# A change to a kernel

A Trainium2 kernel in raw Bass. Each change is traced through the code before it is run; then its result is given, and at the end why.

## The inputs

From the reference program:

~~~python
D_MODEL = 1024
BATCH = 1
SEQ = 512
DEPTH = 2
N_MIXERS = 3
N_HEADS = 8
HEAD_DIM = 128
WIDTH = N_HEADS * HEAD_DIM
ROPE_THETA = 10000.0
NORM_EPS = 1e-6
Q_BLOCK = 128
MOBA_BLOCK = 256
MOBA_TOPK = 3
MOBA_Q_CHUNK = 8
DIFF_SUB_DIM = HEAD_DIM // 2
DIFF_LAMBDA_STD = 0.1
kernel_name = "hybrid_moba_fox_diffattn_gated"
_drawn_inputs = setup_inputs
def setup_inputs(seed: int = 0) -> dict:
    key = jax.random.key(seed)
    ks = jax.random.split(key, 20)
    na, nbl, nc = _layers_of(0), _layers_of(1), _layers_of(2)
    f32 = jnp.float32
    w_in_scale = D_MODEL ** -0.5
    w_out_scale = WIDTH ** -0.5
    def gain(k, shape):
        return 1.0 + 0.02 * jax.random.normal(k, shape, f32)
    return {
        "x": jax.random.normal(ks[0], (BATCH, SEQ, D_MODEL), f32),
        "norm_g": gain(ks[1], (DEPTH, D_MODEL)),
        "w_out": jax.random.normal(ks[2], (DEPTH, WIDTH, D_MODEL), f32) * w_out_scale,
        "a_w_in": jax.random.normal(ks[3], (na, D_MODEL, 4 * WIDTH), f32) * w_in_scale,
        "a_q_norm": gain(ks[4], (na, HEAD_DIM)),
        "a_k_norm": gain(ks[5], (na, HEAD_DIM)),
        "b_w_in": jax.random.normal(ks[6], (nbl, D_MODEL, 4 * WIDTH + N_HEADS), f32) * w_in_scale,
        "b_f_bias": jax.random.uniform(ks[7], (nbl, N_HEADS), f32, minval=1.0, maxval=4.0),
        "b_q_norm": gain(ks[8], (nbl, HEAD_DIM)),
        "b_k_norm": gain(ks[9], (nbl, HEAD_DIM)),
        "c_w_in": jax.random.normal(ks[10], (nc, D_MODEL, 4 * WIDTH), f32) * w_in_scale,
        "c_q_norm": gain(ks[11], (nc, DIFF_SUB_DIM)),
        "c_k_norm": gain(ks[12], (nc, DIFF_SUB_DIM)),
        "c_lambda_q1": DIFF_LAMBDA_STD * jax.random.normal(ks[13], (nc, DIFF_SUB_DIM), f32),
        "c_lambda_k1": DIFF_LAMBDA_STD * jax.random.normal(ks[14], (nc, DIFF_SUB_DIM), f32),
        "c_lambda_q2": DIFF_LAMBDA_STD * jax.random.normal(ks[15], (nc, DIFF_SUB_DIM), f32),
        "c_lambda_k2": DIFF_LAMBDA_STD * jax.random.normal(ks[16], (nc, DIFF_SUB_DIM), f32),
        "c_subln": gain(ks[17], (nc, HEAD_DIM)),
    }
def setup_inputs(seed=0):
    import zlib
    import numpy as np
    out = dict(_drawn_inputs(seed))
    spreads = {}
    factors = {'norm_g': 5.593, 'a_q_norm': 8.0, 'a_k_norm': 8.0, 'b_q_norm': 8.0, 'b_k_norm': 8.0}
    for name, (base, spread) in spreads.items():
        noise = np.random.default_rng([zlib.crc32(name.encode()), seed]).standard_normal(out[name].shape)
        drawn = base * np.exp(spread * noise) if base else spread * noise
        out[name] = __import__('jax').numpy.asarray(drawn.astype(out[name].dtype))
    for name, factor in factors.items():
        out[name] = (out[name] * factor).astype(out[name].dtype)
    return out
~~~

## The kernel

This version passes the check below. Parts that the changes do not touch are left out, as marked.

~~~python
from contextlib import ExitStack
import concourse.bass as bass
import concourse.mybir as mybir
P = 128
SEQ = 512
DM = 1024
HEADS = 8
LAYERS = 2
TILES = SEQ // P
KC = DM // P
CH = 4 * P
OUT_CHUNKS = DM // CH
# ... lines 13 to 17 left out
SCALE = float(P) ** -0.5
# ... lines 19 to 23 left out
F32R = mybir.dt.float32r
BF16 = mybir.dt.bfloat16
ALU = mybir.AluOpType
ACT = mybir.ActivationFunctionType
AX = mybir.AxisListType
S_AT = {3: (3, 0), 2: (4, 0), 1: (5, 0), 0: (5, 256)}
T_ORDER = (3, 2, 1, 0)
PT_AT = {0: (3, 0), 1: (4, 0), 2: (5, 0), 3: (5, 256)}
# ... lines 32 to 39 stand in the diff
def build_trunk(nc, x, norm_g, w_out, a_w_in, a_q_norm, a_k_norm, b_w_in, b_f_bias, b_q_norm,
                b_k_norm, rope_cos, rope_sin, out):
    with ExitStack() as ctx:
        def sb(name, shape, dt=F32):
            return ctx.enter_context(nc.sbuf_tensor(name, shape, dt))
        def sem(name):
            return ctx.enter_context(nc.semaphore(name))
        xs = sb("xs", [P, TILES, DM])
        hT_hi = sb("hT_hi", [P, KC, SEQ], F32R)
        hT_lo = sb("hT_lo", [P, KC, SEQ], F32R)
        w_raw = sb("w_raw", [P, RAW, CH])
        w_hi = sb("w_hi", [P, 2, KC, CH], F32R)
        w_lo = sb("w_lo", [P, 2, KC, CH], F32R)
        with nc.sbuf_tensor("first_raw", [P, KC, CH], F32) as first_raw, \
             nc.sbuf_tensor("wf_raw", [P, KC, HEADS], F32) as wf_raw, \
             nc.sbuf_tensor("gains", [P, 2, P], F32) as gains:
            pass
        yT_hi = sb("yT_hi", [P, HEADS, SEQ], F32R)
        yT_lo = sb("yT_lo", [P, HEADS, SEQ], F32R)
# ... lines 59 to 67 left out
        gz = sb("gz", [P, 2, SEQ])
        cos_t = sb("cos_t", [P, TILES, 2, P])
        sin_t = sb("sin_t", [P, TILES, 2, P])
        ident = sb("ident", [P, P])
        gain_col = sb("gain_col", [P, KC])
# ... lines 73 to 76 left out
        junk = sb("junk", [P, 2, P], BF16)
        wf = sb("wf", [P, KC, LO_ROW + HEADS], F32R)
# ... lines 79 to 85 left out
        eps = sb("eps", [P, 2])
# ... lines 87 to 96 left out
        tables_in = sem("tables_in")
        x_half = [sem(f"x_half{n}") for n in range(2)]
        gain_turned = sem("gain_turned")
        gain_set = sem("gain_set")
        rawsq_set = sem("rawsq_set")
        rawms_set = sem("rawms_set")
        rawrs_set = sem("rawrs_set")
        epsraw_set = sem("epsraw_set")
# ... lines 105 to 110 stand in the diff
        qk_gain_in = sem("qk_gain_in")
        first_in = [sem(f"first_in{k}") for k in range(KC)]
        raw_in = [sem(f"raw_in{n}") for n in range(RAW)]
        out_saved = sem("out_saved")
        const_steps = sem("const_steps")
        consts_set = sem("consts_set")
        tables_set = sem("tables_set")
        ones_set = sem("ones_set")
        whi_set = sem("whi_set")
        wlo_set = sem("wlo_set")
        wlo_odd = sem("wlo_odd")
# ... lines 122 to 149 left out
        yhi_set = sem("yhi_set")
        ylo_set = sem("ylo_set")
# ... lines 152 to 165 left out
        def wait(eng, s, n):
            if not isinstance(n, int) or n > 0:
                eng.wait_ge(s, n)
        def f32(ap):
            return ap.bitcast(F32)
        def bcast(ap, n):
            return ap.unsqueeze(1).broadcast_to([ap.shape[0], n, ap.shape[1]])
        def qkv_bank(layer, h, t):
            return (0, 1, 3, 4)[t] if layer == 0 and isinstance(h, int) and h == 0 else t % 2
        def raw_chunk(j, k):
            if isinstance(j, int) and j < 2:
# ... lines 177 to 186 left out
        sin_flat = sin_t[:, :, :, :].rearrange("p a b n -> p (a b n)")
        cos_flat = cos_t[:, :, :, :].rearrange("p a b n -> p (a b n)")
# ... lines 189 to 216 left out
        def _(sp):
            w_in = (a_w_in, b_w_in)
            def load_job(layer, h, src_of, bias=False, ks=range(KC)):
                j = JOBS * layer + h
                for k in ks:
                    sp.wait_ge(wlo_set, KC * j + k - RAW + 1)
# ... lines 223 to 225 left out
            def load_chunk(dst, src, loaded):
                if len(src.shape) == 3:
                    dst = dst.rearrange("p (g n) -> p g n", n=P)
                sp.dma_start(dst, src).then_inc(loaded, 16)
            def load_first(ks):
                for k in ks:
                    load_chunk(first_raw[:, k, :], head_src(0, 0)(k), first_in[k])
            def head_src(layer, h):
                def src(k):
                    rows = w_in[layer][0, k * P:(k + 1) * P, 0:4 * DM].rearrange("p (g n) -> p g n", g=4)
                    return rows[:, :, bass.ds(h * P, P)]
                return src
            def out_src(layer, c):
                return lambda k: w_out[layer, k * P:(k + 1) * P, c * CH:(c + 1) * CH]
            def load_x(t):
                sp.dma_start(xs[:, t, :], x[0, t * P:(t + 1) * P, :]).then_inc(x_in[t], 16)
# ... lines 242 to 251 stand in the diff
                sp.dma_start(r_row[:, :], r_rows.rearrange("p t -> (p t)").partition_broadcast(P)).then_inc(r_in, 16)
            def load_tables():
                for m in range(2):
                    sp.dma_start(gains[:, m, :], (a_q_norm, a_k_norm)[m][0].partition_broadcast(P)).then_inc(tables_in, 16)
                sp.dma_start(cos_t[:, :, 1, :], rope_cos.rearrange("(t p) n -> p t n", p=P)).then_inc(tables_in, 16)
                sp.dma_start(sin_t[:, :, 1, :], rope_sin.rearrange("(t p) n -> p t n", p=P)).then_inc(tables_in, 16)
            def load_forget():
                sp.dma_start(wf_raw[:, :, :], b_w_in[0, :, 4 * DM:].rearrange("(k p) n -> p k n", p=P)).then_inc(small_in, 16)
                sp.dma_start(fbias[:, :], b_f_bias[0].rearrange("(h o) -> h o", o=1)).then_inc(small_in, 16)
# ... lines 261 to 275 stand in the diff
                sp.dma_start(c_row, c_rows[bass.ds(h, 1), :].rearrange("o n -> (o n)").partition_broadcast(P)).then_inc(c_in, 16)
            for layer in range(LAYERS):
                if layer == 1:
                    load_job(layer, 0, head_src(layer, 0), ks=range(RAW, KC))
                    load_job(layer, 1, head_src(layer, 1))
                    sp.wait_ge(f_step, 4)
                    sp.dma_start(c_rows, f_all).then_inc(c_stored, 16)
                    sp.wait_ge(c_stored, 16)
                    load_c(0)
                with sp.Fori(2, HEADS) as h:
# ... lines 286 to 288 left out
                if layer + 1 < LAYERS:
                    load_job(layer + 1, 0, head_src(layer + 1, 0), ks=range(RAW))
                    sp.wait_ge(ylo_set, HEADS * (layer + 1))
                    sp.dma_start(gz[:, :, :].rearrange("p a n -> p (a n)"),
                                 norm_g[layer + 1].partition_broadcast(P)).then_inc(gain_in[layer + 1], 16)
                    sp.dma_start(cos_t[:, 0, 0, :], b_q_norm[0].partition_broadcast(P)).then_inc(qk_gain_in, 16)
                    sp.dma_start(cos_t[:, 0, 1, :], b_k_norm[0].partition_broadcast(P)).then_inc(qk_gain_in, 16)
            for n, (_, t, cols) in enumerate(out_parts):
                sp.wait_ge(x_added, TILES * OUT_CHUNKS * (LAYERS - 1) + n + 1)
                sp.dma_start(out[0, t * P:(t + 1) * P, cols], xs[:, t, cols]).then_inc(out_saved, 16)
            sp.wait_ge(out_saved, 16 * len(out_parts))
        @block.tensor
        def _(pe):
# ... lines 302 to 311 left out
            def turn_gain():
                pe.wait_ge(gain_in[0], 16)
                pe.transpose(banks[:, GAIN_BANK, 0:KC], gz[0:KC, 0, 0:P], ident[0:KC, 0:KC]).then_inc(gain_turned, 1)
            def turn_hidden(layer, t):
                for half in range(2):
                    turn_half(layer, t, half)
            def turn_half(layer, t, half):
                if unscaled(layer, t):
                    buf = xs[:, t, :]
                    pe.wait_ge(x_half[half] if t == 0 else x_in[t], 16)
                else:
                    buf = normed(layer, t)
                    pe.wait_ge(xn_set, 2 * scaled_count(layer, t) - 1 + half)
                if layer:
                    wait(pe, hTlo_set, 2 * (t - 1) + half + 1 if t else 0)
                    wait(pe, rawlo_set, 0 if t else KC * TILES)
                else:
                    wait(pe, rawlo_set, (KC * (t - 1) if t == 3 else 0) + 4 * half + 4 if t > 1 else 0)
                for k in range(4):
                    c = half * 4 + k
                    dst = banks[:, turn_bank(layer, t) + half, k * P:(k + 1) * P] if layer else turned(t, c)
                    mm = pe.transpose(dst, buf[:, c * P:(c + 1) * P], ident[:, :])
                mm.then_inc(hT_turned, 1)
            def qkv_part(layer, h, slot, t, ks):
                for k in ks:
                    if isinstance(h, int) and h == 0:
                        if layer == 0:
                            pe.wait_ge(rawlo_set, KC * t + k + 1)
                        elif k % 4 == 0:
                            pe.wait_ge(hTlo_set, 2 * t + k // 4 + 1)
                    mm = three(banks[:, qkv_bank(layer, h, t), 0:3 * P],
                               [((hT_hi[:, k, t * P:(t + 1) * P], hT_lo[:, k, t * P:(t + 1) * P]),
                                 (w_hi[:, slot, k, 0:3 * P], w_lo[:, slot, k, 0:3 * P]))], k == 0, k == KC - 1)
                if k == KC - 1:
                    mm.then_inc(a_done, 1)
            def qkv(layer, h, slot, t):
                a = TILES * (HEADS * layer + h) + t
                wait(pe, qkn_set, a - 1)
                if isinstance(a, int) and a == TILES:
                    for k in range(KC):
                        first_w(1, k)
                        qkv_part(layer, h, slot, t, (k,))
                    return
                if t == 0:
                    pe.wait_ge(wlo_set, KC * (JOBS * layer + h + 1))
                qkv_part(layer, h, slot, t, range(KC))
            def first_w(j, k):
                if k in DVE_FIRST:
                    pe.wait_ge(wlo_odd, len(DVE_FIRST) * j + DVE_FIRST.index(k) + 1)
                else:
                    pe.wait_ge(wlo_set, KC * j + sum(by for n, by in POOL_FIRST.items() if n <= k))
            def zproj(layer, h, slot):
                g = HEADS * layer + h
                wait(pe, gate_set, g)
                mm = three(banks[:, Z_BANK, :],
                           [((w_hi[:, slot, k, 3 * P:], w_lo[:, slot, k, 3 * P:]),
                             (hT_hi[:, k, :], hT_lo[:, k, :])) for k in range(KC)], True, True)
# ... lines 369 to 414 left out
            def project(layer, c, t, ks, first, last):
                mm = three(banks[:, unit_bank(c, t), :],
                           [((yT_hi[:, k, t * P:(t + 1) * P], yT_lo[:, k, t * P:(t + 1) * P]),
# ... lines 418 to 420 left out
            def project_part(bank, t, cols):
                w = slice(cols.start - CH, cols.stop - CH)
                mm = three(banks[:, bank, 0:w.stop - w.start],
                           [((yT_hi[:, k, t * P:(t + 1) * P], yT_lo[:, k, t * P:(t + 1) * P]),
                             (w_hi[:, 1, k, w], w_lo[:, 1, k, w])) for k in range(HEADS)], True, True)
                mm.then_inc(o_done, 1)
            def forget():
# ... lines 428 to 430 left out
                for k in range(KC):
                    pe.matmul(banks[0:LO_ROW + HEADS, FORGET_BANK, :], wf[:, k, :], hT_hi[:, k, :], start=k == 0, stop=False)
                    mm = pe.matmul(banks[0:LO_ROW + HEADS, FORGET_BANK, :], wf[:, k, :], hT_lo[:, k, :],
                                   start=False, stop=k == KC - 1)
                mm.then_inc(f_done, 1)
            def first(layer):
                if layer == 0:
                    pe.wait_ge(consts_set, 1)
# ... lines 439 to 453 stand in the diff
                        qkv_part(layer, 0, 0, 1, (k,))
                    qkv_part(layer, 0, 0, 2, range(4))
                    turn_hidden(layer, 3)
                    qkv_part(layer, 0, 0, 2, range(4, KC))
                    qkv_part(layer, 0, 0, 3, range(KC))
                else:
                    qkv(layer, 0, 0, 0)
# ... lines 461 to 477 left out
            def last(layer):
# ... lines 479 to 481 left out
                pe.wait_ge(wlo_set, KC * (JOBS * layer + HEADS + 1))
                pe.wait_ge(ylo_set, g - 2)
# ... lines 484 to 488 left out
                pe.wait_ge(ylo_set, g - 1)
# ... lines 490 to 498 left out
                pe.wait_ge(wlo_set, KC * (JOBS * layer + HEADS + 2))
                project(layer, 1, 0, range(5), True, False)
                pe.wait_ge(ylo_set, g)
# ... lines 502 to 516 left out
        def _(act):
            def split_w(layer, h, slot, ks):
                j = JOBS * layer + h
                for k in ks:
                    if k == 0:
                        if isinstance(h, int) and h < 2:
                            wait(act, o_done, TILES * (OUT_CHUNKS * (layer - 1) + h + 1))
                        else:
                            wait(act, z_done, HEADS * layer + h - 1)
                    raw = raw_chunk(j, k)
                    if isinstance(j, int) and j == 0:
                        act.wait_ge(first_in[k], 16)
                    elif isinstance(j, int) and j == 1:
                        act.wait_ge(first_in[k - RAW] if k >= RAW else raw_in[k], 32 if k >= RAW else 16)
                    else:
                        act.wait_ge(raw_in[k % RAW], 16 * (2 * (j - 1) + k // RAW))
                    act.activation(w_hi[:, slot, k, :], raw, ACT.Copy).then_inc(whi_set, 1)
            def square_x(layer, t):
                if layer == 1:
                    act.wait_ge(x_added, TILES * OUT_CHUNKS * layer - TILES + t + 1)
                elif t == 0:
                    for half in range(2):
                        act.wait_ge(x_half[half], 16)
# ... lines 540 to 547 left out
                else:
                    act.activation(hT_hi[:, :, t * P:(t + 1) * P], xs[:, t, :].rearrange("p (k n) -> p k n", k=KC),
                                   ACT.Square, scale=DM ** -0.5, accum_out=ssx[:, t, 0:1]).then_inc(xsq_set, 1)
            def split_hidden(layer, t):
                for half in range(2):
                    split_half(layer, t, half)
            def split_half(layer, t, half):
                n = TILES * layer + t
                act.wait_ge(hT_turned, 2 * n + half + 1)
                if layer == 0:
                    for c in range(4):
                        k = 4 * half + c
                        act.activation(hT_hi[:, k, t * P:(t + 1) * P],
                                       turned(t, k), ACT.Copy, scale=gain_col[:, k:k + 1]).then_inc(rawhi_set, 1)
                    return
                act.activation(hT_hi[:, 4 * half:4 * half + 4, t * P:(t + 1) * P],
                               banks[:, turn_bank(layer, t) + half, :].rearrange("p (k n) -> p k n", k=4),
                               ACT.Copy).then_inc(hThi_set, 1)
            def read_qkv(layer, h, s, t):
# ... lines 567 to 570 left out
                for m in range(2):
                    sq = act.activation(junk[:, m, :], banks[:, qkv_bank(layer, h, t), m * P:(m + 1) * P],
                                        ACT.Square, scale=SCALE, accum_out=ssq[:, t % 2, m:m + 1])
                sq.then_inc(ssq_set, 1)
                v = banks[:, qkv_bank(layer, h, t), 2 * P:3 * P]
                if unscaled(layer, t):
                    if isinstance(h, int) and h == 0:
                        act.wait_ge(rawrs_set, t + 1)
                    act.activation(v_hi[:, s, t, :], v, ACT.Copy, scale=r_raw[:, t:t + 1]).then_inc(vhi_set, 1)
                else:
                    act.activation(v_hi[:, s, t, :], v, ACT.Copy).then_inc(vhi_set, 1)
            def split_qk(layer, h):
                g = HEADS * layer + h
                for m in range(2):
                    act.wait_ge(qk_turned, g + 1)
                    act.activation(qkT_hi[:, m, :], banks[:, QT_BANK + m, :], ACT.Copy).then_inc(qkThi_set, 1)
# ... lines 587 to 593 left out
            def split_probs(layer, h):
                g = HEADS * layer + h
                for n, js in enumerate(PT_GROUPS):
                    w = sum(SEQ - j * P for j in js)
                    c = PT_COL[js[0]]
                    act.wait_ge(p_turned, 3 * g + n + 1)
                    act.activation(pT_hi[:, c:c + w], banks[:, PT_AT[js[0]][0], 0:w], ACT.Copy).then_inc(pThi_set, 1)
            def normalise(layer, h):
                g = HEADS * layer + h
                for n, t in enumerate(T_ORDER):
                    p = probs[:, P_COL[t]:P_COL[t] + P * (t + 1)]
                    act.wait_ge(rinv_set, TILES * g + n + 1)
                    act.activation(p, p, ACT.Copy, scale=rinv[:, t:t + 1]).then_inc(probs_set, 1)
            def split_y(layer, h):
                g = HEADS * layer + h
                act.wait_ge(y_gated, g + 1)
                act.activation(yT_hi[:, bass.ds(h, 1), :].rearrange("p a n -> p (a n)"), gz[:, 1, :],
                               ACT.Copy).then_inc(yhi_set, 1)
            def exp_z(layer, h):
                g = HEADS * layer + h
                act.wait_ge(z_done if layer else zr_set, g + 1)
                wait(act, gate_set, g)
                act.activation(gz[:, 0, :], banks[:, Z_BANK, :], ACT.Exp, scale=-1.0).then_inc(ez_set, 1)
                act.wait_ge(ez_set, g + 1)
                act.activation(gz[:, 0, :], gz[:, 0, :], ACT.Copy, bias=1.0).then_inc(ez1_set, 1)
# ... lines 619 to 644 stand in the diff
                    act.activation(wf[:, :, 0:HEADS], wf_raw[:, :, :], ACT.Copy).then_inc(wf_split, 1)
                else:
                    read_qkv(layer, 0, 0, 0)
                    split_hidden(layer, TILES - 1)
                    split_w(layer, 1, 1, (0, 1))
                    read_qkv(layer, 0, 0, 1)
                    split_w(layer, 1, 1, (2, 3))
                    act.wait_ge(f_done, 1)
                    act.activation(f_lo, banks[LO_ROW:LO_ROW + HEADS, FORGET_BANK, :], ACT.Copy).then_inc(f_act, 1)
# ... lines 654 to 658 left out
                    split_w(layer, 1, 1, (4, 5))
                    read_qkv(layer, 0, 0, 3)
                split_w(layer, 1, 1, (6, 7))
                if layer == 1:
                    exp_z(layer, 0)
            def begin(layer, h):
                split_qk(layer, h)
                if not isinstance(h, int) or h > 0:
                    split_y(layer, h - 1)
            def period(layer, h, s):
# ... lines 669 to 673 left out
                split_w(layer, h + 2, s, (0,))
                read_qkv(layer, h + 1, 1 - s, 1)
                split_w(layer, h + 2, s, (1,))
# ... lines 677 to 679 left out
                split_w(layer, h + 2, s, (2,))
                normalise(layer, h)
                split_w(layer, h + 2, s, (3,))
                read_qkv(layer, h + 1, 1 - s, 2)
                split_w(layer, h + 2, s, (4, 5))
                read_qkv(layer, h + 1, 1 - s, 3)
                split_probs(layer, h)
                split_w(layer, h + 2, s, (6, 7))
                if layer == 1:
                    exp_z(layer, h + 1)
            def last(layer):
# ... lines 691 to 694 left out
                split_w(layer, h + 2, 1, (0, 1, 2, 3))
                exps(layer, h)
                normalise(layer, h)
                split_w(layer, h + 2, 1, (4, 5))
                split_probs(layer, h)
                split_w(layer, h + 2, 1, (6, 7))
                split_y(layer, h)
                if layer + 1 < LAYERS:
                    split_w(layer + 1, 0, 0, range(RAW - 1))
                    for t in range(TILES):
                        square_x(layer + 1, t)
                        if t >= 1:
                            split_hidden(layer + 1, t - 1)
                        split_w(layer + 1, 0, 0, NEXT_W[t])
# ... lines 709 to 711 left out
        def _(dve):
            def save_gain():
                dve.wait_ge(gain_turned, 1)
                dve.tensor_copy(gain_col[:, :], banks[:, GAIN_BANK, 0:KC]).then_inc(gain_set, 1)
            def norm_x(layer, t):
                for half in range(2):
                    norm_half(layer, t, half)
            def norm_half(layer, t, half):
                n = TILES * layer + t
                buf = normed(layer, t)
                cols = slice(half * DM // 2, (half + 1) * DM // 2)
                dve.wait_ge(xrs_set, scaled_count(layer, t))
                if layer == 0:
                    dve.tensor_scalar(buf[:, cols], xs[:, t, cols], ssx[:, t, 1:2], None, ALU.mult).then_inc(xn_set, 1)
# ... lines 726 to 728 left out
                dve.scalar_tensor_tensor(out=buf[:, cols], in0=xs[:, t, cols], scalar=ssx[:, t, 1:2],
                                         in1=gz[:, half, :], op0=ALU.mult, op1=ALU.mult).then_inc(xn_set, 1)
            def split_hidden(layer, t):
                for half in range(2):
                    split_half(layer, t, half)
            def split_half(layer, t, half):
                if layer == 0:
                    for c in range(4):
                        k = 4 * half + c
                        together = 4 if t else 2
                        if k % together == 0:
                            dve.wait_ge(rawhi_set, KC * t + k + together)
                        dve.scalar_tensor_tensor(out=hT_lo[:, k, t * P:(t + 1) * P],
                                                 in0=turned(t, k),
                                                 scalar=gain_col[:, k:k + 1], in1=f32(hT_hi[:, k, t * P:(t + 1) * P]),
                                                 op0=ALU.mult, op1=ALU.subtract).then_inc(rawlo_set, 1)
                    return
                dve.wait_ge(hThi_set, 2 * t + half + 1)
                dst = slice(4 * half, 4 * half + 4), slice(t * P, (t + 1) * P)
                dve.tensor_tensor(hT_lo[:, dst[0], dst[1]],
                                  banks[:, turn_bank(layer, t) + half, :].rearrange("p (k n) -> p k n", k=4),
                                  f32(hT_hi[:, dst[0], dst[1]]), ALU.subtract).then_inc(hTlo_set, 1)
            def split_first_w(j, ks):
                for k in ks:
# ... lines 753 to 761 stand in the diff
                v = banks[:, qkv_bank(layer, h, t), 2 * P:3 * P]
                if unscaled(layer, t):
                    dve.scalar_tensor_tensor(out=v_lo[:, s, t, :], in0=v, scalar=r_raw[:, t:t + 1], in1=f32(v_hi[:, s, t, :]),
                                             op0=ALU.mult, op1=ALU.subtract).then_inc(vlo_set, 1)
                else:
                    dve.tensor_tensor(v_lo[:, s, t, :], v, f32(v_hi[:, s, t, :]), ALU.subtract).then_inc(vlo_set, 1)
            def scale_z(layer, h):
                if isinstance(h, int) and h == 0:
# ... lines 770 to 772 left out
                dve.tensor_tensor(part, part, r_row[:, :].rearrange("p (n t) -> p t n", t=UNSCALED), ALU.mult).then_inc(zr_set, 1)
            def norm_qk(layer, h, t):
# ... lines 775 to 777 left out
                if layer == 1:
                    for m in range(2):
                        last = dve.scalar_tensor_tensor(out=qkn[:, t, m, :], in0=banks[:, qkv_bank(layer, h, t), m * P:(m + 1) * P],
                                                        scalar=rstd[:, t % 2, m:m + 1], in1=cos_t[:, 0, m, :],
                                                        op0=ALU.mult, op1=ALU.mult)
                    last.then_inc(qkn_set, 1)
                    return
                for m in range(2):
                    swapped = banks[:, qkv_bank(layer, h, t), m * P:(m + 1) * P].rearrange("p (a n) -> p a n", a=2)[:, ::-1, :]
                    dve.scalar_tensor_tensor(out=rot[:, t % 2, m].rearrange("p (a n) -> p a n", a=2), in0=swapped,
                                             scalar=rstd[:, t % 2, m:m + 1],
                                             in1=sin_t[:, t, m].rearrange("p (a n) -> p a n", a=2),
                                             op0=ALU.mult, op1=ALU.mult).then_inc(rot_set, 1)
                dve.wait_ge(rot_set, 4 * a + 2)
                for m in range(2):
                    part = banks[:, qkv_bank(layer, h, t), m * P:(m + 1) * P]
                    dve.scalar_tensor_tensor(out=part, in0=part, scalar=rstd[:, t % 2, m:m + 1], in1=cos_t[:, t, m],
                                             op0=ALU.mult, op1=ALU.mult).then_inc(rot_set, 1)
# ... lines 796 to 807 left out
            def split_qk(layer, h):
                g = HEADS * layer + h
                for m in range(2):
                    dve.wait_ge(qkThi_set, 2 * g + m + 1)
                    dve.tensor_tensor(qkT_lo[:, m, :], banks[:, QT_BANK + m, :], f32(qkT_hi[:, m, :]),
                                      ALU.subtract).then_inc(qkTlo_set, 1)
            def maxima(layer, h):
                g = HEADS * layer + h
                if isinstance(g, int) and g == 0:
# ... lines 817 to 836 left out
            def split_probs(layer, h):
                g = HEADS * layer + h
                for n, js in enumerate(PT_GROUPS):
                    w = sum(SEQ - j * P for j in js)
                    c = PT_COL[js[0]]
                    dve.wait_ge(pThi_set, 3 * g + n + 1)
                    dve.tensor_tensor(pT_lo[:, c:c + w], banks[:, PT_AT[js[0]][0], 0:w], f32(pT_hi[:, c:c + w]),
                                      ALU.subtract).then_inc(pTlo_set, 1)
            def gate_y(layer, h):
# ... lines 846 to 848 left out
                dve.tensor_tensor(gz[:, 1, :], banks[:, Y_BANK, :], gz[:, 1, :], ALU.mult).then_inc(y_gated, 1)
            def low_y(layer, h):
                g = HEADS * layer + h
                dve.wait_ge(yhi_set, g + 1)
                row = bass.ds(h, 1)
                dve.tensor_tensor(yT_lo[:, row, :].rearrange("p a n -> p (a n)"), gz[:, 1, :],
                                  f32(yT_hi[:, row, :].rearrange("p a n -> p (a n)")),
                                  ALU.subtract).then_inc(ylo_set, 1)
            def silu_part(layer, h, n):
                g = HEADS * layer + h
                part = gz[:, 0, n * P:(n + 1) * P]
# ... lines 860 to 862 left out
                if n == 3:
                    dve.wait_ge(ez1_set, 5 * g + 5)
                    wait(dve, ylo_set, g)
                    dve.tensor_tensor(gz[:, 1, :], banks[:, Z_BANK, :], gz[:, 0, :], ALU.mult).then_inc(gate_set, 1)
# ... lines 867 to 876 left out
            def forget_logits():
# ... lines 878 to 881 left out
                dve.scalar_tensor_tensor(out=f_exp, in0=f_all, scalar=-1.0, in1=f_all, op0=ALU.mult,
                                         op1=ALU.max).then_inc(f_step, 1)
            def cumulate():
                dve.wait_ge(f_act, 3)
                dve.scalar_tensor_tensor(out=f_lo, in0=f_all, scalar=0.0, in1=f_exp, op0=ALU.min,
                                         op1=ALU.subtract).then_inc(f_step, 1)
                dve.wait_ge(f_step, 3)
                dve.wait_ge(ones_set, 1)
                dve.tensor_tensor_scan(f_all, ones, f_lo, 0.0, ALU.mult, ALU.subtract).then_inc(f_step, 1)
            def first(layer):
# ... lines 892 to 914 stand in the diff
                else:
                    dve.wait_ge(qk_gain_in, 32)
                    dve.tensor_scalar(cos_t[:, 0, 0, :], cos_t[:, 0, 0, :], SCALE, None, ALU.mult).then_inc(tables_set, 1)
                    dve.wait_ge(tables_set, 3)
                    split_v(layer, 0, 0, 0)
                    split_hidden(layer, TILES - 1)
                    norm_qk(layer, 0, 0)
# ... lines 922 to 930 left out
            def begin(layer, h):
                if not isinstance(h, int) or h > 0:
                    gate_y(layer, h - 1)
                split_qk(layer, h)
            def late_y(layer, h):
                if not isinstance(h, int) or h > 0:
                    low_y(layer, h - 1)
            def period(layer, h, s):
                begin(layer, h)
                split_v(layer, h + 1, 1 - s, 0)
                norm_qk(layer, h + 1, 0)
                maxima(layer, h)
                if layer == 0:
                    scale_z(layer, h)
# ... lines 945 to 958 stand in the diff
                begin(layer, h)
                if layer == 0:
                    scale_z(layer, h)
                late_y(layer, h)
                for n in range(2):
                    silu_part(layer, h, n)
                maxima(layer, h)
# ... lines 966 to 968 left out
                split_probs(layer, h)
                gate_y(layer, h)
                low_y(layer, h)
# ... lines 972 to 975 left out
                for u in range(TILES * OUT_CHUNKS):
                    add_unit(layer, u)
                    t = u - TILES
                    if t >= 0:
                        norm_x(layer + 1, t)
                        if t >= 1:
                            split_hidden(layer + 1, t - 1)
# ... lines 983 to 985 left out
        def _(pool):
            def split_w(layer, h, slot, ks, by=1):
                j = JOBS * layer + h
                for k in ks:
                    wait(pool, whi_set, KC * j + k + 1)
                    raw = raw_chunk(j, k)
                    pool.tensor_tensor(w_lo[:, slot, k, :], raw, f32(w_hi[:, slot, k, :]),
                                       ALU.subtract).then_inc(wlo_set, by)
            def rstd_x(layer, t):
# ... lines 995 to 1000 left out
                pool.tensor_tensor(msx[:, t:t + 1], ssx[:, t, 0:1], eps[:, 0:1], ALU.add).then_inc(added, 1)
# ... lines 1002 to 1004 left out
                if unscaled(layer, t):
                    pool.tensor_tensor(eps_raw[:, t, :], msx[:, t:t + 1].broadcast_to([P, 2]), eps[:, :],
                                       ALU.mult).then_inc(epsraw_set, 1)
            def rstd_qk(layer, h, t):
# ... lines 1009 to 1011 left out
                if isinstance(h, int) and h == 0 and unscaled(layer, t):
                    pool.wait_ge(epsraw_set, t + 1)
                least = eps_raw[:, t, :] if unscaled(layer, t) else eps[:, :]
# ... lines 1015 to 1020 left out
            pool.memset(eps[:, :], EPS)
            pool.memset(power[:, :], -0.5).then_inc(const_steps, 1)
            pool.wait_ge(const_steps, 1)
            pool.affine_select(out=ident[:, :], in_=ident[:, :], compare_op=ALU.not_equal, fill=1.0, base=0,
                               pattern=[[-1, P]], channel_multiplier=1)
            pool.affine_select(out=strip[:, SEQ - P:], in_=strip[:, SEQ - P:], compare_op=ALU.is_ge, fill=MASKED, base=0,
                               pattern=[[-1, P]], channel_multiplier=1).then_inc(consts_set, 1)
            pool.wait_ge(consts_set, 1)
            def first(layer):
# ... lines 1030 to 1054 stand in the diff
                    return
                pool.wait_ge(qkn_set, TILES * HEADS)
                pool.memset(ones, 1.0).then_inc(ones_set, 1)
                rstd_qk(layer, 0, 0)
                for t in range(1, TILES):
# ... lines 1060 to 1065 stand in the diff
                for t in T_ORDER:
                    w = P * (t + 1)
                    added = pool.tensor_tensor(bias_of[t], c_row[:, 0:w], strip[:, SEQ - w:], ALU.add)
                added.then_inc(bias_set, 1)
            def period(layer, h, s):
                if layer == 1 and not isinstance(h, int):
                    mask_bias(h)
                rstd_qk(layer, h + 1, 0)
                if layer == 1 and isinstance(h, int):
# ... lines 1075 to 1080 stand in the diff
                rstd_qk(layer, h + 1, 3)
                split_w(layer, h + 2, s, (6, 7))
            def last(layer):
                if layer == 1:
                    mask_bias(HEADS - 1)
                split_w(layer, HEADS + 1, 1, range(KC))
                if layer + 1 < LAYERS:
                    split_w(layer + 1, 0, 0, range(RAW - 1))
                    for t in range(TILES):
                        rstd_x(layer + 1, t)
                        split_w(layer + 1, 0, 0, NEXT_W[t])
# ... lines 1092 to 1095 left out
def rope_constants():
    import numpy as np
    half = P // 2
# ... lines 1099 to 1101 left out
    assert cos.shape == (SEQ, half)
    return np.concatenate([cos, cos], 1), np.concatenate([-sin, sin], 1)
def kernel(**inputs):
# ... lines 1105 to 1111 left out
    for name, a in given.items():
# ... lines 1113 to 1119 left out
~~~

## The check

Each version is built for the chip and then run in the instruction-level simulator with its race detector on. The run must end, and the outputs must be finite and agree with the reference within bounds. A version can fail by a data race, a semaphore race, a deadlock, NaN or inf, wrong values, a read of memory that it has not written, or a refusal by the build. The simulator fills memory that was never written with NaN and refuses most reads of bytes that still belong to an earlier tile.

## Change 1, to the kernel above

~~~diff
--- before.py
+++ after.py
@@ -32,8 +32,8 @@
 P_COL = {t: sum(P * (u + 1) for u in range(t)) for t in range(TILES)}
 PT_COL = {j: sum(SEQ - P * i for i in range(j)) for j in range(TILES)}
 PT_GROUPS = ((0,), (1,), (2, 3))
-POOL_FIRST = {0: 1, 1: 1, 2: 2, 4: 2, 6: 2}
-DVE_FIRST = (3, 5, 7)
+POOL_FIRST = {1: 2, 2: 1, 4: 2, 6: 2, 7: 1}
+DVE_FIRST = (0, 3, 5)
 NEXT_W = ((3, 4), (5, 6), (7,), ())
 QUAD = 32
 QUADS = P // QUAD
@@ -105,6 +105,7 @@
         r_stored = sem("r_stored")
         r_in = sem("r_in")
         zr_set = sem("zr_set")
+        cos_set = sem("cos_set")
         rawhi_set = sem("rawhi_set")
         rawlo_set = sem("rawlo_set")
         gain_in = [sem(f"gain_in{n}") for n in range(LAYERS)]
@@ -242,10 +243,11 @@
             def load_second():
                 for k in range(RAW):
                     load_chunk(w_raw[:, k, :], head_src(0, 1)(k), raw_in[k])
-                sp.wait_ge(wlo_set, 4)
-                sp.wait_ge(wlo_odd, 1)
+                sp.wait_ge(wlo_set, 3)
+                sp.wait_ge(wlo_odd, 2)
                 for k in range(RAW, KC):
                     load_chunk(first_raw[:, k - RAW, :], head_src(0, 1)(k), first_in[k - RAW])
+                load_forget()
                 sp.wait_ge(rawrs_set, UNSCALED)
                 sp.dma_start(r_rows, r_raw[:, :]).then_inc(r_stored, 16)
                 sp.wait_ge(r_stored, 16)
@@ -261,15 +263,13 @@
             for half in range(2):
                 cols = slice(half * DM // 2, (half + 1) * DM // 2)
                 sp.dma_start(xs[:, 0, cols], x[0, 0:P, cols]).then_inc(x_half[half], 16)
-                load_first((half,))
             load_x(1)
-            load_first(range(2, 6))
+            load_first(range(6))
             load_x(2)
             load_first((6, 7))
             load_x(3)
             load_tables()
             load_second()
-            load_forget()
             sp.wait_ge(wlo_odd, 2 * len(DVE_FIRST))
             def load_c(h):
                 wait(sp, bias_set, h)
@@ -439,15 +439,9 @@
                     turn_gain()
                     warm_up()
                     turn_hidden(layer, 0)
-                    first_w(0, 0)
-                    qkv_part(layer, 0, 0, 0, (0,))
                     turn_hidden(layer, 1)
-                    for k in (1, 2):
-                        first_w(0, k)
-                        qkv_part(layer, 0, 0, 0, (k,))
-                    qkv_part(layer, 0, 0, 1, range(3))
-                    for k in range(3, KC):
-                        if k == 6:
+                    for k in range(KC):
+                        if k == KC - 1:
                             turn_hidden(layer, 2)
                         first_w(0, k)
                         qkv_part(layer, 0, 0, 0, (k,))
@@ -619,26 +613,24 @@
             def first(layer):
                 if layer == 0:
                     act.dma_start(gz[0:KC, 0, 0:P], norm_g[0].rearrange("(k n) -> k n", k=KC)).then_inc(gain_in[0], 16)
+                    act.activation(junk[0:1, 0, 0:1], eps[0:1, 0:1], ACT.Copy)
                     act.wait_ge(gain_set, 1)
+                    split_hidden(layer, 0)
                     split_w(layer, 0, 0, (0,))
-                    split_half(layer, 0, 0)
+                    split_half(layer, 1, 0)
                     split_w(layer, 0, 0, (1,))
-                    split_half(layer, 0, 1)
-                    split_w(layer, 0, 0, (2,))
-                    split_hidden(layer, 1)
-                    split_w(layer, 0, 0, (3, 4, 5))
-                    split_w(layer, 0, 0, (6, 7))
+                    split_half(layer, 1, 1)
+                    split_w(layer, 0, 0, range(2, KC))
                     split_hidden(layer, 2)
                     square_x(layer, 0)
                     square_x(layer, 1)
+                    split_hidden(layer, 3)
                     read_qkv(layer, 0, 0, 0)
                     read_qkv(layer, 0, 0, 1)
-                    split_hidden(layer, 3)
-                    split_w(layer, 1, 1, (0, 1))
                     for t in (2, 3):
                         square_x(layer, t)
-                    split_w(layer, 1, 1, (2, 3, 4))
                     read_qkv(layer, 0, 0, 2)
+                    split_w(layer, 1, 1, range(5))
                     split_w(layer, 1, 1, (5,))
                     read_qkv(layer, 0, 0, 3)
                     act.wait_ge(small_in, 32)
@@ -753,9 +745,10 @@
                     dve.wait_ge(whi_set, KC * j + k + 1)
                     dve.tensor_tensor(w_lo[:, j, k, :], raw_chunk(j, k), f32(w_hi[:, j, k, :]),
                                       ALU.subtract).then_inc(wlo_odd, 1)
-            def scale_gain():
-                dve.wait_ge(tables_in, 64)
-                dve.tensor_scalar(gains[:, 0, :], gains[:, 0, :], SCALE, None, ALU.mult).then_inc(tables_set, 1)
+            def fold_cosines():
+                for m in range(2):
+                    folded = dve.tensor_tensor(cos_t[:, :, m, :], cos_t[:, :, 1, :], bcast(gains[:, m, :], TILES), ALU.mult)
+                folded.then_inc(cos_set, 1)
             def split_v(layer, h, s, t):
                 a = TILES * (HEADS * layer + h) + t
                 dve.wait_ge(vhi_set, a + 1)
@@ -892,23 +885,25 @@
                 if layer == 0:
                     save_gain()
                     split_hidden(layer, 0)
+                    split_first_w(0, (0,))
                     split_hidden(layer, 1)
                     split_first_w(0, (3, 5))
-                    split_first_w(0, (7,))
                     split_hidden(layer, 2)
-                    scale_gain()
+                    split_hidden(layer, 3)
+                    dve.wait_ge(tables_set, 1)
+                    fold_cosines()
                     split_v(layer, 0, 0, 0)
                     split_v(layer, 0, 0, 1)
-                    split_hidden(layer, 3)
                     dve.wait_ge(tables_set, 2)
+                    dve.wait_ge(cos_set, 1)
                     norm_qk(layer, 0, 0)
                     norm_qk(layer, 0, 1)
                     split_v(layer, 0, 0, 2)
                     norm_qk(layer, 0, 2)
-                    split_first_w(1, (3,))
+                    split_first_w(1, (0,))
                     split_v(layer, 0, 0, 3)
                     norm_qk(layer, 0, 3)
-                    split_first_w(1, (5, 7))
+                    split_first_w(1, (3, 5))
                     dve.wait_ge(wf_split, 1)
                     dve.tensor_tensor(wf[:, :, LO_ROW:LO_ROW + HEADS], wf_raw[:, :, :], f32(wf[:, :, 0:HEADS]),
                                       ALU.subtract).then_inc(wf_split, 1)
@@ -945,14 +940,15 @@
                 split_v(layer, h + 1, 1 - s, 1)
                 norm_qk(layer, h + 1, 1)
                 invert_sums(layer, h)
-                late_y(layer, h)
+                if layer == 1:
+                    late_y(layer, h)
                 for n in range(4):
                     silu_part(layer, h, n)
                 split_v(layer, h + 1, 1 - s, 2)
                 norm_qk(layer, h + 1, 2)
                 split_v(layer, h + 1, 1 - s, 3)
+                split_probs(layer, h)
                 norm_qk(layer, h + 1, 3)
-                split_probs(layer, h)
                 turn_qk(layer, h + 1)
             def last(layer):
                 h = HEADS - 1
@@ -1030,25 +1026,24 @@
                 if layer == 0:
                     for k, by in POOL_FIRST.items():
                         split_w(layer, 0, 0, (k,), by=by)
+                    pool.wait_ge(tables_in, 64)
+                    pool.tensor_scalar(gains[:, 0, :], gains[:, 0, :], SCALE, None, ALU.mult).then_inc(tables_set, 1)
                     for t in range(2):
                         rstd_x(layer, t)
                     pool.wait_ge(tables_set, 1)
                     half = P // 2
                     for m in range(2):
                         for a in range(2):
-                            pool.tensor_tensor(sin_t[:, :, m, a * half:(a + 1) * half],
-                                               sin_t[:, :, 1, a * half:(a + 1) * half],
-                                               bcast(gains[:, m, (1 - a) * half:(2 - a) * half], TILES), ALU.mult)
-                        folded = pool.tensor_tensor(cos_t[:, :, m, :], cos_t[:, :, 1, :],
-                                                    bcast(gains[:, m, :], TILES), ALU.mult)
+                            folded = pool.tensor_tensor(sin_t[:, :, m, a * half:(a + 1) * half],
+                                                        sin_t[:, :, 1, a * half:(a + 1) * half],
+                                                        bcast(gains[:, m, (1 - a) * half:(2 - a) * half], TILES), ALU.mult)
                     folded.then_inc(tables_set, 1)
                     rstd_qk(layer, 0, 0)
                     rstd_qk(layer, 0, 1)
                     for t in (2, 3):
                         rstd_x(layer, t)
-                    split_w(layer, 1, 1, (0,))
                     rstd_qk(layer, 0, 2)
-                    for k, by in tuple(POOL_FIRST.items())[1:]:
+                    for k, by in POOL_FIRST.items():
                         if k == 4:
                             rstd_qk(layer, 0, 3)
                         split_w(layer, 1, 1, (k,), by=by)
@@ -1060,6 +1055,13 @@
                     split_w(layer, 1, 1, (2 * t - 2, 2 * t - 1))
                     rstd_qk(layer, 0, t)
                 split_w(layer, 1, 1, (6, 7))
+            def low_y(layer, h):
+                g = HEADS * layer + h
+                pool.wait_ge(yhi_set, g + 1)
+                row = bass.ds(h, 1)
+                pool.tensor_tensor(yT_lo[:, row, :].rearrange("p a n -> p (a n)"), gz[:, 1, :],
+                                   f32(yT_hi[:, row, :].rearrange("p a n -> p (a n)")),
+                                   ALU.subtract).then_inc(ylo_set, 1)
             def mask_bias(h):
                 pool.wait_ge(max_set, TILES * (HEADS + h))
                 pool.wait_ge(c_in, 16 * (h + 1))
@@ -1075,6 +1077,8 @@
                     mask_bias(h)
                 split_w(layer, h + 2, s, (0,))
                 rstd_qk(layer, h + 1, 1)
+                if layer == 0 and not (isinstance(h, int) and h == 0):
+                    low_y(layer, h - 1)
                 split_w(layer, h + 2, s, (1, 2, 3))
                 rstd_qk(layer, h + 1, 2)
                 split_w(layer, h + 2, s, (4, 5))
~~~

### Trace

1. The diff, in its order:
   - `POOL_FIRST` becomes {1:2, 2:1, 4:2, 6:2, 7:1} and `DVE_FIRST` (0,3,5). These steer `wlo_set`, `wlo_odd`.
   - New semaphore `cos_set`.
   - SP: `load_second` waits `wlo_set` 3, `wlo_odd` 2; `load_forget` moves inside it; `load_first` is reordered.
   - PE: both turns of tiles 0 and 1 come before any projection; tile 2's turn moves to k=7.
   - ACT: a one-element `activation` from `eps` into `junk`; splits, squares and reads are reordered.
   - DVE: `scale_gain` goes and `fold_cosines` arrives (`gains`, `cos_t`); the first splits are reordered; `late_y` stays in `period` only for layer 1; `split_probs` precedes `norm_qk(…, 3)`.
   - Pool: scales `gains`, folds only sines, and gains `low_y` in layer 0 periods (`gz`, `yT_hi`, `yT_lo`, `ylo_set`).

2. Do the first-chunk counts agree? Pool takes k=1,2,4,6,7, leaving `wlo_set` at 2, 3, 5, 7, 8. `first_w` computes `sum(by … if n <= k)` and gets the same values. For j=1 they are 10, 11, 13, 15, 16. DVE gives `wlo_odd` 1, 2, 3 for k=0,3,5, then 4, 5, 6. `2 * len(DVE_FIRST)` is 6. The counts match.

3. Does overwriting `first_raw` remain safe? The formula `16 * (2 * (j - 1) + k // RAW)` means two loads per slot per job, so RAW is 4. Job 1 chunks 4..7 overwrite `first_raw[0..3]`. Their low-part readers are DVE for 0 and 3 (`wlo_odd` 2) and Pool for 1 and 2 (`wlo_set` 3). Each of those waited `whi_set` at k+1, so ACT's reads are done as well. Both SP waits fit exactly.

4. Can `load_forget` arrive wrongly? It adds 32 to `small_in`, and ACT keeps `act.wait_ge(small_in, 32)`. Its source and destination need nothing from the `rawrs_set` wait it now precedes. The move closes.

5. Are the tables ordered? Two gains, cosines and sines make 64 on `tables_in`. Pool waits for 64, scales `gains[:, 0, :]` and raises `tables_set` to 1. DVE waits for 1 before `fold_cosines`, so the DMA data is ordered through Pool. Fold m=0 reads slot 1, and m=1 then reads that same slot and overwrites it in place. Pool touches only `sin_t` afterwards and raises `tables_set` to 2. DVE waits `tables_set` 2 and `cos_set` 1 before `norm_qk`, covering its own write-to-read hazard. Layer 1's DVE increment still makes 3.

6. Pool's `low_y`: can gz be overwritten beneath it? In period h of layer 0 Pool waits `yhi_set` h, reads `gz[:, 1, :]` and raises `ylo_set` to h. DVE's `silu_part` at n=3 has `wait(dve, ylo_set, g)` before writing that half. For h=1 it waits 1; for h=6 it waits 6. The last head then runs `low_y(6)` and `low_y(7)` on DVE for 7 and 8, only after that wait for 6, so increments from the two engines are ordered.

7. Can that wait deadlock? Pool reaches `low_y(h-1)` after `rstd_qk(h+1, 1)`. DVE needs that rstd for `norm_qk(h+1, 1)`, ahead of silu. `yhi_set` h comes from ACT's `begin`, after DVE's `gate_y(h-1)` in `begin`. No cycle appears in the printed order.

8. `first_raw`, `wf_raw` and `gains` are released before `yT_hi` and `yT_lo` are allocated. Sizes are 16384, 256 and 1024 bytes against 16384 and 16384, so `wf_raw` and `gains` can lie under `yT_lo` head 0. Does Pool's first `low_y(0)` beat DVE's read of `wf_raw` or `gains`? It waits `yhi_set` 1, which follows `y_gated` 1, which DVE raises after those reads on its strict FIFO. Pool's own gain reads precede `tables_set` 2, which DVE waits for before it raises `y_gated` 1. ACT's `wf_raw` copy precedes its `split_y`. This closes.

9. PE's turn of tile 1 formerly followed `first_w(0, 0)` and the projection wait `rawlo_set` 1. Now only `x_in[1]` guards it. Does it meet DVE's read of GAIN_BANK or reads of tile 0? The bodies of `turned` and the value of `GAIN_BANK` are left out, so printed lines do not settle it. For t=2 the explicit waits are 4 and 8 and for t=3 they are 20 and 24, so reuse there remains guarded. `split_hidden(3)` on ACT now precedes the first two reads, but PE turns tile 3 without needing those reads, so no cycle arises.

10. Does DVE's `split_probs` move matter? It waits `pThi_set`. ACT's `split_probs` comes after `read_qkv(…, 3)`, whose squares and v read need PE's projection. Nothing in the printed ACT order needs DVE's `norm_qk(h+1, 3)` first. The PE order for probability transposes is partly left out; no cycle is shown.

11. ACT's new line: `act.activation(junk[0:1, 0, 0:1], eps[0:1, 0:1], ACT.Copy)`. Who writes `eps` before it? The only printed writer is Pool's `pool.memset(eps[:, :], EPS)`, in the same block. It is followed by `memset(power…).then_inc(const_steps, 1)` and later `consts_set`. ACT's `first(0)` issues its gain DMA, then this activation, then `act.wait_ge(gain_set, 1)`. The gain wait does link to Pool, through DVE, PE and PE's `wait_ge(consts_set, 1)`, but it comes after the read.

12. Could something earlier order it? Issuing `act.dma_start` waits for nothing, and `first` is the first work of ACT's stream after the helper definitions; the short left-out driver shows no wait. The Trainium skill's architecture page says engines have separate instruction streams that synchronise only through semaphores. So ACT's read and Pool's memset of `eps[0, 0]` are unordered. The value goes only to `junk`, overwritten by later squares, so no output depends on it; the conflict on the bytes stands regardless.

13. Ranking: the `eps` access is unordered on every schedule and sits at the start of the kernel. If ACT runs ahead of the memset, the same read also meets unwritten bytes, which depends on timing. The possible bank meeting in step 9 is weaker and later. The rest of the rework closes. The forecast is a data race on `eps` between ACT's warming activation and Pool's memset.

Verdict before the run: it fails with a data race (chance of passing: 14 in 100).

### Result

The version failed with a data race.

~~~text
RaceCondition: Single-core race (core 0)
READ(eps) without proper synchronization with prior op WRITE(eps) which is Pool instruction #8, but this READ is only synchronized with Pool instructions through #4.
Prior Instruction I-4486 :  PL Memset out=[dt.float32@eps_set:[[2, 128], [1, 2]]] mode=Const constant=897988541 
Current Instruction I-2392 : ACT Activation out=[dt.bfloat16@junk_set:[[256, 1], [1, 1]]] in=[dt.float32@eps_set:[[2, 1], [1, 1]], 0, 1, 0] func=ActivationFunctionType.Copy 
~~~

## Trying a fix

Steps 11 and 12 found this fault. The READ is ACT's one-element activation from `eps` into `junk`; the WRITE is Pool's `eps` memset, instruction #8, while ACT is ordered only through #4. A `consts_set` wait must precede the read.

~~~diff
--- before.py
+++ after.py
@@ -614,4 +614,5 @@
                 if layer == 0:
                     act.dma_start(gz[0:KC, 0, 0:P], norm_g[0].rearrange("(k n) -> k n", k=KC)).then_inc(gain_in[0], 16)
+                    act.wait_ge(consts_set, 1)
                     act.activation(junk[0:1, 0, 0:1], eps[0:1, 0:1], ACT.Copy)
                     act.wait_ge(gain_set, 1)
~~~

Pool raises `consts_set` after the `eps` memset and after its own `const_steps` wait, so the new wait orders the read. PE already waits for the same count, and the gain DMA is issued before the wait, so neither the count nor a cycle is a new risk. Faults that the first could hide remain: the early write to `junk` against a left-out `warm_up`, and tile 1's turn against `GAIN_BANK`. A pass is more likely than not. Chance of passing: 80 in 100.

The patched version passed the check.

The run confirms that the `consts_set` wait closes the race and that neither doubt in the forecast, `junk` or `GAIN_BANK`, fails the check; the patched version was not run on a chip. It cures the fault and keeps the activation ahead of the `gain_set` wait, giving up only its overlap with Pool's constant setup. "must precede the read" is too strong: moving the line below `act.wait_ge(gain_set, 1)` would order it too.

## Why change 1 failed

The rule is that a read which is to follow another engine's write of the same bytes needs a wait on its own engine, before it, that links to that write. The message applies it, and the Trainium skill's architecture page supports it: engines run separate streams and synchronise only through semaphores. Before the change, the printed lines read `eps` only on Pool, the engine that writes it, so by those lines ACT needed no such wait for `eps`.

On a chip the order would be just as open, but the value goes to one element of `junk`. The printed lines only write `junk`, as the discarded elementwise output of the squares, whose useful result is `accum_out`. By the printed code the race changes no output, so the objection is the checker's alone (not run on a chip). That the line was meant as an early warm-up of ACT is likely, but nothing printed says so.

The trace in hindsight. The forecast was right. Step 11 decided it by asking who writes `eps` and seeing that the `gain_set` wait stands after the read. Step 12 added that the value is dead, though its claim about ACT's driver rested on left-out lines; the message confirms that no earlier wait orders the read.

Step 5 is false in "Pool touches only `sin_t` afterwards": Pool's sine fold also reads `gains[:, m, ...]`, and `rstd_x` writes `msx` before it. DVE only reads `gains` at that point, so the step's conclusion holds.

Step 9 was left open on the hidden `turned` and `GAIN_BANK`. The patched version keeps that PE order and passes, so the doubt is settled for the simulator only.

To carry over. When a change adds an instruction to an engine's stream or moves one earlier in it, even one whose result is thrown away, find each operand that another engine or a DMA writes first, and check that a semaphore wait on the reading engine that links to that write stands before the line, not after it.
